# A change to a kernel

A Trainium2 kernel in Tile for eight cores. Each change is traced through the code before it is run; then its result is given, and at the end why.

## The inputs

From the reference program:

~~~python
D_MODEL = 1024
BATCH = 1
SEQ = 1024
DEPTH = 1
GRID_W = 64
CTX_LEN = 256
RET_HEADS = 8
RET_DK = 64
RET_DV = 64
RET_W = RET_HEADS * RET_DK
RET_VW = RET_HEADS * RET_DV
RET_CHUNK = 128
NA_HEADS = 8
NA_DH = 64
NA_W = NA_HEADS * NA_DH
NA_WIN_H = 8
NA_WIN_W = 16
D_FF = 4 * D_MODEL
ROPE_BASE = 10000.0
EPS = 1e-6
NEG_INF = -1e30
IN_COLS = 2 * RET_W + 2 * RET_VW + 3 * NA_W + 2 * D_MODEL
SPLIT_AT = (RET_W, 2 * RET_W, 2 * RET_W + RET_VW, 2 * RET_W + 2 * RET_VW,
            2 * RET_W + 2 * RET_VW + NA_W, 2 * RET_W + 2 * RET_VW + 2 * NA_W,
            2 * RET_W + 2 * RET_VW + 3 * NA_W)
kernel_name = 'hybrid_retention_natten_dit_block'
_drawn_inputs = setup_float32
def setup_float32(seed: int = 0) -> dict:
    key = jax.random.key(0)
    ks = jax.random.split(key, 18)
    def nrm(k, shape, s):
        return jax.random.normal(k, shape, jnp.float32) * s
    base_logit = jnp.asarray(np.log(2.0 ** (5 + np.arange(RET_HEADS)) - 1.0), jnp.float32)
    return {
        'x': nrm(ks[0], (BATCH, SEQ, D_MODEL), 1.0),
        'c': nrm(ks[1], (BATCH, D_MODEL), 1.0),
        'ctx': nrm(ks[2], (BATCH, CTX_LEN, D_MODEL), 1.0),
        'c_ctx': nrm(ks[3], (D_MODEL,), 1.0),
        'w_ada': nrm(ks[4], (DEPTH, D_MODEL, 6 * D_MODEL), 0.5 * D_MODEL ** -0.5),
        'b_ada': nrm(ks[5], (DEPTH, 6 * D_MODEL), 0.02),
        'norm_pre_mix': 1.0 + nrm(ks[6], (DEPTH, D_MODEL), 0.02),
        'norm_post_mix': 1.0 + nrm(ks[7], (DEPTH, D_MODEL), 0.02),
        'norm_pre_ffn': 1.0 + nrm(ks[8], (DEPTH, D_MODEL), 0.02),
        'norm_post_ffn': 1.0 + nrm(ks[9], (DEPTH, D_MODEL), 0.02),
        'w_in': nrm(ks[10], (DEPTH, D_MODEL, IN_COLS), D_MODEL ** -0.5),
        'ret_decay_logit': base_logit[None, None, :] + nrm(ks[11], (DEPTH, 2, RET_HEADS), 0.05),
        'w_ret_out': nrm(ks[12], (DEPTH, RET_VW, D_MODEL), RET_VW ** -0.5),
        'na_rpb': nrm(ks[13], (DEPTH, NA_HEADS, 2 * NA_WIN_H - 1, 2 * NA_WIN_W - 1), 0.02),
        'w_na_out': nrm(ks[14], (DEPTH, NA_W, D_MODEL), NA_W ** -0.5),
        'w_o': nrm(ks[15], (DEPTH, D_MODEL, D_MODEL), D_MODEL ** -0.5),
        'w_ff1': nrm(ks[16], (DEPTH, D_MODEL, D_FF), D_MODEL ** -0.5),
        'w_ff2': nrm(ks[17], (DEPTH, D_FF, D_MODEL), D_FF ** -0.5),
    }
def setup_float32(seed=0):
    import zlib
    import numpy as np
    out = dict(_drawn_inputs(seed))
    spreads = {}
    factors = {'norm_pre_mix': 4.958,
     'norm_post_mix': 22.74,
     'norm_pre_ffn': 30.889,
     'norm_post_ffn': 32.518,
     'na_rpb': 30.199}
    for name, (base, spread) in spreads.items():
        noise = np.random.default_rng([zlib.crc32(name.encode()), seed]).standard_normal(out[name].shape)
        drawn = base * np.exp(spread * noise) if base else spread * noise
        out[name] = __import__('jax').numpy.asarray(drawn.astype(out[name].dtype))
    for name, factor in factors.items():
        out[name] = (out[name] * factor).astype(out[name].dtype)
    return out
def setup_inputs():
    return {k: jnp.asarray(v).astype(jnp.bfloat16) for k, v in setup_float32(0).items()}
~~~

## The kernel

This version passes the check below. Parts that the changes do not touch are left out, as marked.

~~~python
import numpy as np
import ml_dtypes
import concourse.bass as bass
from concourse import mybir
from concourse.libnrt import PhysicalAddress, get_dma_mask_from_physical, logical_to_physical_core_id
BF = mybir.dt.bfloat16
F32 = mybir.dt.float32
ACTF = mybir.ActivationFunctionType
ALU = mybir.AluOpType
AX = mybir.AxisListType
GROUPS = [list(range(8))]
P = 128
BIG = 1e30
OFF = {
    "rbs": 51200,
    "xoT": 81920,
    "za": 141312,
    "ycat": 57856,
    "D": 49152,
    "every": 0,
    "w1_0": 0,
    "w1_1": 8192,
# ... lines 23 to 98 left out
def input_shard_spec():
    c8 = ("core_a", "core_b", "hbm")
    return {
        "na_rpb": (None, c8, None, None),
        "ret_decay_logit": (None, None, c8),
    }
def _tables():
# ... lines 106 to 114 left out
    cb = np.concatenate([cosd, sind], 1).astype(ml_dtypes.bfloat16)
    sel = np.repeat((np.arange(20)[:, None] % 10 == np.arange(10)[None, :]), P, 1).astype(ml_dtypes.bfloat16)
    A = np.maximum(idx[None, :] - idx[:, None], 0).astype(np.float32)
    B = np.maximum(idx[:, None] - idx[None, :], 0).astype(np.float32)
    E = np.where(idx[:, None] < 64, idx[None, :] + 1, P - idx[None, :]).astype(np.float32)
# ... lines 120 to 123 left out
    c0 = np.stack([np.maximum(c - 8, 0), c, np.minimum(c + 8, 16)], 1)
# ... lines 125 to 128 left out
    cf = np.concatenate([A, B, E, jr, cr, rm, cm], 1).astype(np.float32)
    return np.eye(P).astype(ml_dtypes.bfloat16), cb, cf, sel
def kernel(tc, ins, outs):
# ... lines 132 to 135 left out
    cb_d = nc.inline_tensor(cb_np)
    cf_d = nc.inline_tensor(cf_np)
    pad_d = nc.dram_tensor("rpb_pad", [P, 1120], BF)
# ... lines 139 to 145 left out
    def after(dma, inst):
        tc.add_manual_dep(dma.ins, inst.ins.name, sync_dep, reason="pace")
        return dma
# ... lines 149 to 154 left out
    ):
        def T(name, shape, dt):
            return mp.tile(shape, dt, name=name, offset=OFF[name])
        def big():
            return pp.tile([P, 1024], F32, name="big", tag="big")
        def mm():
            return pp.tile([P, 512], F32, name="mm", tag="mm")
        def tp():
            return pp.tile([P, 8, P], BF, name="tp", tag="tp")
        def tpf():
            return pp.tile([P, 512], F32, name="tpf", tag="tp")
        def flat(ap):
            return ap.rearrange("p a b -> p (a b)")
        cb = p.tile([P, cb_np.shape[1]], BF, name="cb")
        cf = p.tile([P, cf_np.shape[1]], F32, name="cf")
        identt = p.tile([P, P], BF, name="ident")
        ident = identt[:]
# ... lines 172 to 176 left out
        ag1 = p.tile([P, 8, 4], F32, name="ag1")
        m2 = p.tile([P, 8, 4], F32, name="m2")
        G = p.tile([P, 8, 256], BF, name="G")
        yT = p.tile([P, 8, P], BF, name="yT")
        xT = T("xT", [P, 8, 1024], BF)
        xcT = T("xcT", [P, 8, 256], BF)
        psg = p.tile([P, 8, 10], F32, name="psg")
        cc_cm = tc.collective(replica_groups=GROUPS, shared_outs=[ag1[:], m2[:], G[:], yT[:], xT[:], xcT[:], psg[:]], sems=9)
        cc = cc_cm.__enter__()
        def send(i, dst, src, **kw):
            return cc.remote_dma_broadcast_einops(dst, src, remote_sem=cc.sems[i], **kw)
        def recv(i, inc, dst):
            return cc.wait_inc(cc.sems[i], inc, acquire=[dst])
        v1 = T("v1", [16, P], BF)
        v1b = T("v1b", [24, P], BF)
        lg = p.tile([P, 2], BF, name="lg")
        rp = T("rp", [1, 1120], BF)
        ones = p.tile([P, P], BF, name="ones")
        nc.gpsimd.memset(ones[:], 1.0)
        neghalf = p.tile([P, 8], F32, name="neghalf")
# ... lines 197 to 207 left out
        w7 = T("w7", [P, 8, 7, 64], BF)
        def loadw(slot, s):
            return nc.sync.dma_start(out=w7[:, :, slot, :], in_=w_in4[:, :, s, bass.ds(pid * 64, 64)])
        xs = T("xs", [P, 10, P], BF)
# ... lines 212 to 217 left out
        def spin(n, w=512):
            d = big()
            for _ in range(n):
                nc.tensor.matmul(d[:, 0:w], lhsT=ones[:], rhs=ones[:].unsqueeze(1).to_broadcast([P, w // P, P]), start=True, stop=True)
        ssx = p.tile([P, 10], F32, name="ssx")
        rsx = p.tile([P, 10], F32, name="rsx")
        warm = p.tile([P, 1], F32, name="warm")
        nc.scalar.activation(out=warm[:], in_=ones[:, 0:1], func=ACTF.Tanh)
        spin(4)
        pv = tp()
        nc.tensor.transpose(pv[:, 0, 0:16], v1[:], ident[0:16, 0:16])
        spin(3)
        vc = p.tile([P, 40], F32, name="vc")
        nc.vector.tensor_copy(vc[:, 0:16], pv[:, 0, 0:16])
        th = p.tile([P, 16], F32, name="th")
        nc.scalar.activation(out=th[:], in_=vc[:, 0:16], func=ACTF.Tanh, scale=0.5)
        nc.vector.tensor_scalar(out=th[:], in0=th[:], scalar1=0.5, scalar2=0.5, op0=ALU.mult, op1=ALU.add)
        sil = p.tile([P, 16], F32, name="sil")
        nc.vector.tensor_tensor(out=sil[:], in0=th[:], in1=vc[:, 0:16], op=ALU.mult)
        sl = p.tile([P, 4, 8], BF, name="sl")
# ... lines 238 to 240 left out
        lf = p.tile([P, 2], F32, name="lf")
        ax = p.tile([P, 2], F32, name="ax")
        u = p.tile([P, 2], F32, name="u")
        nc.scalar.activation(out=ax[:], in_=lg[:], func=ACTF.Abs)
        nc.scalar.activation(out=u[:], in_=ax[:], func=ACTF.Exp, scale=-1.0)
        nc.vector.tensor_scalar(out=u[:], in0=u[:], scalar1=1.0, scalar2=None, op0=ALU.add)
        nc.scalar.activation(out=ax[:], in_=u[:], func=ACTF.Ln)
        nc.vector.tensor_scalar(out=lf[:], in0=lg[:], scalar1=0.0, scalar2=None, op0=ALU.min)
        nc.scalar.activation(out=warm[:], in_=ones[:, 0:1], func=ACTF.Tanh)
        pa = mm()
        for j in range(2):
            for k in range(8):
                nc.tensor.matmul(pa[:, 4 * j:4 * j + 4], lhsT=wada1[:, k, j * P:(j + 1) * P], rhs=sl[:, :, k], start=(k == 0), stop=(k == 7))
        pas = p.tile([P, 8], F32, name="pas")
        nc.vector.tensor_copy(pas[:], pa[:, 0:8])
        pav = pas[:].rearrange("p (j l) -> p j l", l=4)
        am = p.tile([P, 2, 2], F32, name="am")
        am_ = nc.vector.tensor_tensor(out=am[:], in0=pav[:, :, 0:2], in1=pav[:, :, 2:4], op=ALU.add)
        n_ = send(0, ag1[:], flat(am[:]), repeat="R p c -> S p R c")
        recv(0, n_, ag1[:])
        after(loadw(4, 6), am_)
        loadw(5, 0)
        loadw(6, 3)
        nc.sync.dma_start(out=rp[:, 4 * 48 + 16:19 * 48 + 16].rearrange("o (r k) -> o r k", k=48)[:, :, 0:31], in_=ins["na_rpb"][0, 0].unsqueeze(0))
        spin(5)
        xsT = T("xsT", [P, 10, P], BF)
        for b0, b1 in ((0, 8), (8, 10)):
            pt = tp()
            for b in range(b0, b1):
                nc.tensor.transpose(pt[:, b - b0, :], xs[:, b, :], ident)
            nc.vector.tensor_copy(xsT[:, b0:b1], pt[:, 0:b1 - b0, :])
        pst = p.tile([P, 10], F32, name="pst")
        for b in range(10):
            sq = wk.tile([P, P], BF, name="sqs", tag="sq" if b < 6 else "gp")
            if b < 6:
                nc.scalar.activation(out=sq[:], in_=xs[:, b, :], func=ACTF.Square, scale=1.0 / 32, accum_out=pst[:, b:b + 1])
            else:
                nc.vector.tensor_tensor_reduce(out=sq[:], in0=xs[:, b, :], in1=xs[:, b, :], scale=1.0 / 1024, scalar=0.0, op0=ALU.mult, op1=ALU.add, accum_out=pst[:, b:b + 1])
        def share(i, dst, src):
            recv(i, send(i, dst, src, repeat="R p c -> S p R c"), dst)
        share(4, xT[:, :, 0:256], flat(xsT[:, 0:2]))
        share(6, psg[:], pst[:])
        share(5, xT[:, :, 256:640], flat(xsT[:, 2:5]))
        share(7, xT[:, :, 640:1024], flat(xsT[:, 5:8]))
        share(8, xcT[:], flat(xsT[:, 8:10]))
        pv = tp()
        nc.tensor.transpose(pv[:, 0, 0:24], v1b[:], ident[0:24, 0:24])
        nc.vector.tensor_copy(vc[:, 16:40], pv[:, 0, 0:24])
        spin(7)
        lv = p.tile([P, 1], F32, name="lv")
        ln8 = p.tile([P, 1], F32, name="ln8")
        tmp = wk.tile([P, P], F32, name="mtmp", tag="sw")
        tmp2 = wk.tile([P, P], F32, name="mtmp2", tag="sw")
        dmask = p.tile([P, P], BF, name="dmask")
        qdec = p.tile([P, P], BF, name="qdec")
        g128 = p.tile([P, 1], F32, name="g128")
        kd = p.tile([P, 6], F32, name="kd")
        kde = p.tile([P, 6], F32, name="kde")
        nc.vector.memset(ln8[:], float(-np.log(8.0)))
        w1v = ins["w_ff1"][0].rearrange("(k p) f -> p k f", p=P)
        w2v = ins["w_ff2"][0].rearrange("(k p) f -> p k f", p=P)
        w1 = {}
        w2 = {}
        pace = []
        def paced(dma):
            if len(pace) > 1:
                after(dma, pace[-2])
            pace.append(dma)
            return dma
        def loadw1(i):
            w1[i] = T(f"w1_{i}", [P, 8, 512], BF)
            return paced(nc.sync.dma_start(out=w1[i][:], in_=w1v[:, :, i * 512:(i + 1) * 512]))
        def loadw2(n, q):
            w2[n, q] = T(f"w2_{n}{q}", [P, 8, 512], BF)
            return paced(nc.sync.dma_start(out=w2[n, q][:], in_=w2v[:, q * 8:q * 8 + 8, n * 512:(n + 1) * 512]))
        tk = T("tk", [P, 8, 5, 64], BF)
        wf = T("wf", [P, 8, 7, 64], BF)
        wc = T("wc", [P, 8, 5, 64], BF)
        wgf = T("wgf", [P, 8, 256], BF)
        bb = p.tile([P, 320], BF, name="bb")
        def tokproj(t):
            if t < 2:
                ps = ptk[:, t * 512:t * 512 + 512]
            else:
                ps = mm()
            for k in range(8):
                nc.tensor.matmul(ps[:, 0:320], lhsT=xT[:, k, t * P:(t + 1) * P], rhs=flat(wf[:, k, 2:7, :]), start=(k == 0), stop=(k == 7))
            return ps
        def tokevac(t, ps):
            nc.vector.scalar_tensor_tensor(out=flat(tk[:, t]), in0=ps[:, 0:320], scalar=rsx[:, t:t + 1], in1=bb[:], op0=ALU.mult, op1=ALU.add)
        qst = T("qst", [P, 1024], BF)
        kst = T("kst", [P, 1024], BF)
        kcst = p.tile([P, 256], BF, name="kcst")
        sg = p.tile([P, 8, 64], BF, name="sg")
        tg = wk.tile([P, 8, 64], BF, name="tg", tag="gp")
        qk = T("qk", [P, 8, 3, 64], BF)
        kw = T("kw", [P, 8, 2, 64], BF)
        def rope(hf):
            s = slice(hf * 4, hf * 4 + 4)
            sw = wk.tile([P, 4, 2, 64], BF, name="sw", tag="sw")
            for h0, h1 in ((0, 32), (32, 0)):
                nc.vector.tensor_tensor(out=sw[:, :, :, h0:h0 + 32], in0=tk[:, s, 0:4:3, h1:h1 + 32],
                                        in1=sind[:, s, h0:h0 + 32].unsqueeze(2).to_broadcast([P, 4, 2, 32]), op=ALU.mult)
            nc.vector.tensor_tensor(out=qk[:, s, 0:2], in0=tk[:, s, 0:4:3, :], in1=cosd[:, s].unsqueeze(2).to_broadcast([P, 4, 2, 64]), op=ALU.mult)
            nc.vector.tensor_tensor(out=qk[:, s, 0:2], in0=qk[:, s, 0:2], in1=sw[:], op=ALU.add)
            nc.scalar.copy(out=qk[:, s, 2], in_=qk[:, s, 1])
        qkt = {}
        def qkproj(n):
            w = 512 if n < 2 else 256
            ps = mm()
            for k in range(8):
                nc.tensor.matmul(ps[:, 0:w], lhsT=flat((wf if n < 2 else wc)[:, k, 0:2, :]),
                                 rhs=xT[:, k, n * 512:(n + 1) * 512] if n < 2 else xcT[:, k, :], start=(k == 0), stop=(k == 7))
            tt = qkt[n] = wk.tile([P, 512], F32, name="tt", tag="sb")
            nc.vector.tensor_tensor(out=tt[:, 0:w], in0=ps[:, 0:w], in1=rbs[:, n * 512:n * 512 + w], op=ALU.mult)
            kd_ = kst[:, n * 512:(n + 1) * 512] if n < 2 else kcst[:]
            nc.scalar.activation(out=kd_[64:128], in_=tt[64:128, 0:w], func=ACTF.Identity, bias=bt[64:128, n // 2:n // 2 + 1])
            if n < 2:
                s = slice(n * 512, (n + 1) * 512)
                nc.scalar.activation(out=qst[0:64, s].rearrange("p (C r c) -> p r C c", C=4, r=8), in_=tt[0:64, :].rearrange("p (r C c) -> p r C c", C=4, r=8),
                                     func=ACTF.Identity, scale=-0.125, bias=bq[:, 0:1])
                nc.gpsimd.tensor_copy(qst[64:128, s], qst[0:64, s])
        def klow(n):
            w = 512 if n < 2 else 256
            kd_ = kst[:, n * 512:(n + 1) * 512] if n < 2 else kcst[:]
            nc.vector.scalar_tensor_tensor(out=kd_[0:64], in0=qkt[n][64:128, 0:w], scalar=bt[64:128, n // 2:n // 2 + 1], in1=kd_[64:128], op0=ALU.add, op1=ALU.subtract)
        rhl = p.tile([P, 2, 10], BF, name="rhl")
        rsT = p.tile([20, P], BF, name="rsT")
        rbs = T("rbs", [P, 1280], F32)
        def row_rstd():
            nc.vector.tensor_copy(rhl[:, 0, :], rsx[:])
            nc.vector.tensor_tensor(out=rhl[:, 1, :], in0=rsx[:], in1=rhl[:, 0, :], op=ALU.subtract)
        def row_rstd_t():
            prs = tp()
            nc.tensor.transpose(prs[0:20, 0, :], flat(rhl[:]), ident)
            nc.vector.tensor_copy(rsT[:], prs[0:20, 0, :])
        def row_bcast():
            rb = [big(), big()]
            for t in range(10):
                nc.tensor.matmul(rb[t // 8][:, t % 8 * P:(t % 8 + 1) * P], lhsT=sel[:, t, :], rhs=rsT[:], start=True, stop=True)
            nc.scalar.copy(out=rbs[:, 0:1024], in_=rb[0][:])
            nc.scalar.copy(out=rbs[:, 1024:1280], in_=rb[1][:, 0:256])
        m1 = p.tile([P, 2, 16], F32, name="m1")
        amul = p.tile([P, 2, 8], F32, name="amul")
        shb = p.tile([P, 2, 8], BF, name="shb")
        nc.vector.tensor_tensor(out=m1[:].rearrange("p l g -> p g l"), in0=ag1[:].rearrange("p r (j l) -> p (r j) l", l=2),
                                in1=vc[:, 24:40].unsqueeze(2).to_broadcast([P, 16, 2]), op=ALU.add)
        nc.vector.scalar_tensor_tensor(out=amul[:], in0=m1[:, :, 8:16], scalar=1.0, in1=vc[:, 16:24].unsqueeze(1).to_broadcast([P, 2, 8]), op0=ALU.add, op1=ALU.mult)
        shb_ = nc.vector.tensor_copy(shb[:], m1[:, :, 0:8])
        after(loadw(0, 4), shb_)
        loadw(1, 5)
        nc.sync.dma_start(out=cb[:], in_=cb_d[:])
        sel = T("D", [20, 10, P], BF)
        nc.sync.dma_start(out=flat(sel[:]), in_=sel_d[:])
        nc.sync.dma_start(out=cf[:], in_=cf_d[:])
        nc.sync.dma_start(out=pad_d[:], in_=rp[:].unsqueeze(1).to_broadcast([1, P, 1120]))
        rt = T("rt", [P, 16, 48], BF)
        wg = T("wg", [P, 8, 256], BF)
        nc.sync.dma_start(out=wg[:], in_=w_in[:, :, bass.ds(pid * 256 + 3584, 256)])
        v2 = T("v2", [28, P], BF)
        nc.sync.dma_start(out=v2[24:28, :], in_=ins["b_ada"][0][bass.ds(pid * 512 + 2048, 512)].rearrange("(k p) -> k p", p=P))
        for j, nm in enumerate(("norm_post_mix", "norm_pre_ffn", "norm_post_ffn")):
            nc.sync.dma_start(out=v2[8 * j:8 * j + 8, :], in_=ins[nm][0].rearrange("(k p) -> k p", p=P))
        pda = pad_d[:]
        src = bass.AP(pda.tensor, pda.offset + 7 * 48 + 15, [[16 * 1120 - 48, 8], [1119, 16], [1, 768]])
        nc.sync.dma_start(out=flat(rt[:]), in_=src)
        wada2 = T("wada2", [P, 8, 512], BF)
        nc.sync.dma_start(out=wada2[:], in_=w_ada[:, :, bass.ds(pid * 512 + 2048, 512)])
        wm = T("wm", [P, 8, 1024], BF)
        paced(nc.sync.dma_start(out=wm[0:64], in_=ins["w_ret_out"][0].rearrange("(h p) f -> p h f", p=64)))
        paced(nc.sync.dma_start(out=wm[64:128], in_=ins["w_na_out"][0].rearrange("(h p) f -> p h f", p=64)))
        msk = T("msk", [P, 512], BF)
        nc.gpsimd.memset(msk[:], 1.0)
        nc.gpsimd.memset(msk[:].rearrange("p (e s) -> p e s", s=8)[:, :, 0], 0.0)
        for k in range(8):
            nc.vector.tensor_scalar(out=wf[:, k, 2:7, :], in0=w7[:, k, 2:7, :], scalar1=amul[:, 0, k:k + 1], scalar2=None, op0=ALU.mult)
        def bias_row(w, l, n):
            ps = mm()
            for k in range(8):
                nc.tensor.matmul(ps[:, 0:n], lhsT=shb[:, l, k:k + 1].to_broadcast([P, P]), rhs=w(k), start=(k == 0), stop=(k == 7))
            return ps
        pb = mm()
        for s_ in (slice(2, 5), slice(5, 7)):
            o = pb[0:2, (s_.start - 2) * 64:(s_.stop - 2) * 64]
            for k in range(8):
                nc.tensor.matmul(o, lhsT=shb[:, :, k], rhs=flat(w7[:, k, s_, :]), start=(k == 0), stop=(k == 7))
        pbs = p.tile([2, 320], BF, name="pbs")
        nc.scalar.copy(out=pbs[:], in_=pb[0:2, 0:320])
        pbb = big()
        bbc = p.tile([P, 192], BF, name="bbc")
        for l, (o, n) in enumerate(((0, 320), (512, 192))):
            nc.tensor.matmul(pbb[:, o:o + n], lhsT=ident[0:2, l:l + 1].to_broadcast([2, P]), rhs=pbs[:, 0:n], start=True, stop=True)
        nc.scalar.copy(out=bb[:], in_=pbb[:, 0:320])
        gtab = T("gtab", [P, 512], F32)
        def decays():
            nc.gpsimd.tensor_tensor(out=kd[:, 0:2], in0=jr, in1=lf[:], op=ALU.mult)
            nc.gpsimd.tensor_tensor(out=kd[:, 2:6].rearrange("p (a b) -> p a b", b=2), in0=cr.rearrange("p (a b) -> p a b", b=2),
                                    in1=lf[:].unsqueeze(1).to_broadcast([P, 2, 2]), op=ALU.mult)
            nc.gpsimd.tensor_scalar(out=tmp[:], in0=tA, scalar1=lf[:, 0:1], scalar2=None, op0=ALU.mult)
            nc.gpsimd.tensor_scalar(out=tmp2[:], in0=tB, scalar1=lf[:, 1:2], scalar2=None, op0=ALU.mult)
            nc.gpsimd.tensor_tensor(out=tmp[:], in0=tmp[:], in1=tmp2[:], op=ALU.add)
        def decay_exps():
            nc.scalar.activation(out=kde[:], in_=kd[:], func=ACTF.Exp, bias=ln8[:, 0:1])
            nc.scalar.activation(out=dmask[:], in_=tmp[:], func=ACTF.Exp, bias=ln8[:, 0:1])
            nc.scalar.activation(out=qdec[:], in_=tE, func=ACTF.Exp, scale=lv[:, 0:1])
            nc.scalar.activation(out=g128[:], in_=lv[:], func=ACTF.Exp, scale=128.0)
        qfb = T("qfb", [P, 8, P], BF)
        qbb = T("qbb", [P, 8, P], BF)
        nc.gpsimd.tensor_tensor(out=lf[:], in0=lf[:], in1=ax[:], op=ALU.subtract)
        nc.gpsimd.tensor_copy(lv[0:64, :], lf[0:64, 0:1])
        nc.gpsimd.tensor_copy(lv[64:128, :], lf[64:128, 1:2])
        nc.gpsimd.memset(qfb[64:128], 0.0)
        nc.gpsimd.memset(qbb[0:64], 0.0)
        nc.vector.tensor_reduce(out=ssx[:], in_=psg[:].rearrange("p r t -> p t r"), axis=AX.X, op=ALU.add)
        nc.gpsimd.tensor_scalar(out=rsx[:], in0=ssx[:], scalar1=1e-6, scalar2=None, op0=ALU.add)
        for c0, c1 in ((0, 2), (2, 10)):
            nc.gpsimd.tensor_tensor(out=rsx[:, c0:c1], in0=rsx[:, c0:c1], in1=neghalf[:, 0:c1 - c0], op=ALU.pow)
        nc.scalar.copy(out=bbc[:], in_=pbb[:, 512:704])
        decays()
        decay_exps()
        def fold_gates(k):
            nc.gpsimd.tensor_tensor(out=wgf[:, k:k + 4, :], in0=wg[:, k:k + 4, :], in1=amul[:, 0, k:k + 4].unsqueeze(2).to_broadcast([P, 4, 256]), op=ALU.mult)
        fold_gates(0)
        fold_gates(4)
        nbr = []
        for v in range(2):
            nb = T(f"nb{v}", [P, 12, 48], BF)
            nc.gpsimd.tensor_tensor(out=nb[:], in0=rm[:, v].unsqueeze(2).to_broadcast([P, 12, 48]), in1=rt[:, 4 - 4 * v:16 - 4 * v, :], op=ALU.subtract)
            nbr.append(nb)
        def bias_table(i):
            v, u = i % 3, 16 - 8 * (i % 3)
            nc.gpsimd.tensor_tensor(out=nbias[i][:, 0:384].rearrange("p (j k) -> p j k", k=32), in0=nbr[i // 3][:, :, u:u + 32],
                                    in1=cm[:, v].unsqueeze(1).to_broadcast([P, 12, 32]), op=ALU.add)
        for i in range(3):
            bias_table(i)
        gv = p.tile([P, 28], F32, name="gv")
        am2 = p.tile([P, 4], F32, name="am2")
        def fold_ctx(k0):
            for k in range(k0, k0 + 4):
                nc.vector.tensor_scalar(out=wc[:, k], in0=w7[:, k, 0:5, :], scalar1=amul[:, 1, k:k + 1], scalar2=None, op0=ALU.mult)
        def fold_qk(k0):
            for k in range(k0, k0 + 4):
                nc.vector.tensor_scalar(out=wf[:, k, 0:2, :], in0=w7[:, k, 0:2, :], scalar1=amul[:, 0, k:k + 1], scalar2=None, op0=ALU.mult)
        ptk = big()
        pst_ = [tokproj(t) for t in range(4)]
        for t in range(8):
            tokevac(t, pst_[t])
            if t == 1:
                row_rstd()
            if t < 4:
                pst_.append(tokproj(t + 4))
            if t in (4, 5):
                fold_qk(4 * t - 16)
            if t == 5:
                rope(0)
            if t == 6:
                fold_ctx(0)
                row_rstd_t()
        CS = (0, 8, 24, 32)
        vw = [T(f"vw{i}", [P, 2, 4, 64], BF) for i in range(2)]
        wo = T("wo", [P, 8, 1024], BF)
        wov = ins["w_o"][0].rearrange("(k p) f -> p k f", p=P)
        xown = p.tile([P, 1024], BF, name="xown")
        xoT = T("xoT", [P, 8, P], BF)
        for c in range(4):
            if c == 2:
                paced(nc.sync.dma_start(out=wo[:, 0:4, :], in_=wov[:, 0:4, :]))
            for q in range(4):
                p0 = q % 2 * 64 + CS[c]
                nc.sync.dma_start(out=vw[c // 2][q * 32:(q + 1) * 32, c % 2], in_=tk[p0:p0 + 32, q // 2:8:2, 2, :])
        paced(nc.sync.dma_start(out=wo[:, 4:8, :], in_=wov[:, 4:8, :]))
        nc.sync.dma_start(out=xown[:], in_=x[bass.ds(pid * P, P), :])
        loadw1(0)
        nc.sync.dma_start(out=xoT[:], in_=xT[:, :, bass.ds(pid * P, P)])
        loadw1(1)
        pbt = mm()
        for k in range(8):
            nc.tensor.matmul(pbt[:, 0:2], lhsT=flat(w7[:, k, 0:2, :]), rhs=shb[:, :, k], start=(k == 0), stop=(k == 7))
        row_bcast()
        fold_ctx(4)
        bt = p.tile([P, 2], F32, name="bt")
        nc.vector.tensor_copy(bt[:], pbt[:, 0:2])
        bq = p.tile([64, 1], F32, name="bq")
        nc.vector.tensor_scalar(out=bq[:], in0=bt[0:64, 0:1], scalar1=-0.125, scalar2=None, op0=ALU.mult)
        rope(1)
        pv2 = tp()
        nc.tensor.transpose(pv2[:, 0, 0:28], v2[:], ident[0:28, 0:28])
        nc.vector.tensor_copy(gv[:], pv2[:, 0, 0:28])
        qT = T("qT", [P, 8, P], BF)
        kT = T("kT", [64, 8, P], BF)
        qkproj(0)
        pk = tp()
        for c in range(8):
            nc.tensor.transpose(pk[0:64, c, :], qk[:, c, 0, :], ident)
        bias_table(3)
        bias_table(4)
        qkproj(1)
        klow(0)
        pq = tp()
        for c in range(8):
            nc.tensor.transpose(pq[:, c, :], flat(qk[:, c, 1:3, :]), ident)
        qkproj(2)
        klow(1)
        klow(2)
        nc.scalar.copy(out=kT[:], in_=pk[0:64])
        rsxh = p.tile([P, 8], F32, name="rsxh")
        rinv = p.tile([P, 8], F32, name="rinv")
        dgi = T("dgi", [P, 8, P], BF)
        nc.vector.tensor_scalar(out=rsxh[:], in0=rsx[:, 0:8], scalar1=0.5, scalar2=None, op0=ALU.mult)
        nc.vector.scalar_tensor_tensor(out=rinv[:], in0=ssx[:, 0:8], scalar=1e-6, in1=rsx[:, 0:8], op0=ALU.add, op1=ALU.mult)
        ycat = T("ycat", [P, 8, P], BF)
        gs = T("gs", [P, 8, 256], BF)
        def gates(t, ps=None, k1=8):
            k0 = 0
            if ps is None:
                ps = mm()
                nc.tensor.matmul(ps[:, 0:256], lhsT=dgi[:, t, :], rhs=bbg[:], start=True, stop=False)
            else:
                k0 = 6
            for k in range(k0, k1):
                nc.tensor.matmul(ps[:, 0:256], lhsT=xT[:, k, t * P:(t + 1) * P], rhs=wgf[:, k, :], start=False, stop=(k == 7))
            return ps if k1 < 8 else nc.scalar.activation(out=gs[:, t, :], in_=ps[:, 0:256], func=ACTF.Tanh, scale=rsxh[:, t:t + 1])
        nap = {}
        def na_scores(t):
            q_ = qst[:, t * P:(t + 1) * P]
            S = big()
            nc.tensor.matmul(S[:, 0:384], lhsT=q_, rhs=kst[:].rearrange("p (r c) -> p r c", c=64)[:, t // 4 * 4:t // 4 * 4 + 12, CS[t % 4]:CS[t % 4] + 32], start=True, stop=True)
            for h in range(2):
                nc.tensor.matmul(S[:, 384 + h * P:512 + h * P], lhsT=q_, rhs=kcst[:, h * P:(h + 1) * P], start=True, stop=True)
            nap[t] = S
        def na_softmax(t):
            S, w = nap[t], 640
            sb = wk.tile([P, 640], F32, name="sb", tag="sb")
            mn = wk.tile([P, 1], F32, name="mn", tag="mn", bufs=4)
            nc.vector.tensor_tensor_reduce(out=sb[:], in0=S[:, 0:w], in1=nbias[t // 4 * 3 + (0, 1, 1, 2)[t % 4]][:],
                                           scale=1.0, scalar=3e38, op0=ALU.add, op1=ALU.min, accum_out=mn[:])
            pr = wk.tile([P, 640], BF, name="pr", tag="pr")
            sm = wk.tile([P, 1], F32, name="sm", tag="sm", bufs=4)
            nc.scalar.activation(out=pr[:], in_=sb[:], func=ACTF.Exp, scale=-1.0, bias=mn[:, 0:1], accum_out=sm[:])
            nap[t] = (pr, sm)
        def na_transpose(t):
            pr, sm = nap[t]
            pt = tp()
            for j in range(5):
                nc.tensor.transpose(pt[:, j, :], pr[:, j * P:(j + 1) * P], ident)
            prT = wk.tile([P, 5, P], BF, name="prT", tag="prT")
            if t % 2 == 0:
                nc.vector.tensor_copy(prT[:], pt[:, 0:5, :])
            else:
                nc.scalar.copy(out=prT[:], in_=pt[:, 0:5, :])
            rc = wk.tile([P, 1], F32, name="rc", tag="rc", bufs=4)
            nc.vector.reciprocal(out=rc[:], in_=sm[:])
            nap[t] = (prT, rc)
        def na_values(t):
            prT, rc = nap[t]
            on_ = mm()
            for j in range(5):
                vv = vw[t % 4 // 2][:, t % 2, t // 4 + j, :] if j < 3 else ck[:, j - 3, 2, :]
                nc.tensor.matmul(on_[:, 0:64], lhsT=prT[:, j, :], rhs=vv, start=(j == 0), stop=(j == 4))
            nc.vector.tensor_scalar(out=ycat[:, t, 64:128], in0=on_[:, 0:64], scalar1=rc[:, 0:1], scalar2=None, op0=ALU.mult)
        def ada_second():
            pa2 = tpf()
            for j in range(4):
                for k in range(8):
                    nc.tensor.matmul(pa2[:, 2 * j:2 * j + 2], lhsT=wada2[:, k, j * P:(j + 1) * P], rhs=sl[:, 0:4:2, k], start=(k == 0), stop=(k == 7))
            pa2v = pa2[:, 0:8].rearrange("p (j l) -> p j l", l=2)
            nc.vector.tensor_tensor(out=am2[:], in0=pa2v[:, :, 0], in1=gv[:, 24:28], op=ALU.add)
            nc.vector.tensor_tensor(out=am2[:], in0=am2[:], in1=pa2v[:, :, 1], op=ALU.add)
            n = send(1, m2[:], am2[:], repeat="R p c -> S p R c")
            loadw2(1, 2)
            loadw2(1, 3)
            return n
        bbg = p.tile([P, 256], BF, name="bbg")
        pbg = bias_row(lambda k: wg[:, k, :], 0, 256)
        nc.scalar.copy(out=bbg[:], in_=pbg[:, 0:256])
        nc.scalar.copy(out=qT[:], in_=pq[:])
        for h in (0, 4):
            nc.gpsimd.tensor_tensor(out=dgi[:, h:h + 4, :], in0=ident.unsqueeze(1).to_broadcast([P, 4, P]), in1=rinv[:, h:h + 4].unsqueeze(2).to_broadcast([P, 4, P]), op=ALU.mult)
        bias_table(5)
        na_scores(0)
        na_scores(1)
        na_softmax(0)
        na_softmax(1)
        for j in range(2):
            nc.vector.tensor_scalar(out=kw[:, :, j, :], in0=qk[:, :, 0, :], scalar1=kde[:, j:j + 1], scalar2=None, op0=ALU.mult)
        nc.scalar.mul(gtab[:], msk[:], g128[:, 0:1])
        nM = ada_second()
        ck = p.tile([P, 2, 3, 64], BF, name="ck")
        for t in range(2):
            ps = mm()
            for k in range(8):
                nc.tensor.matmul(ps[:, 0:192], lhsT=xcT[:, k, t * P:(t + 1) * P], rhs=flat(wc[:, k, 2:5, :]), start=(k == 0), stop=(k == 7))
            nc.vector.scalar_tensor_tensor(out=flat(ck[:, t]), in0=ps[:, 0:192], scalar=rsx[:, 8 + t:9 + t], in1=bbc[:], op0=ALU.mult, op1=ALU.add)
        ckw = T("ckw", [P, 2, 2, 64], BF)
        nc.gpsimd.tensor_tensor(out=ckw[:], in0=ck[:, :, 0, :].unsqueeze(2).to_broadcast([P, 2, 2, 64]),
                                in1=kde[:, 2:6].rearrange("p (t j) -> p t j", j=2).unsqueeze(3).to_broadcast([P, 2, 2, 64]), op=ALU.mult)
        loadw1(3)
        for q_, h in ((qfb, slice(0, 64)), (qbb, slice(64, 128))):
            nc.gpsimd.tensor_tensor(out=q_[h], in0=qT[h], in1=qdec[h].unsqueeze(1).to_broadcast([64, 8, P]), op=ALU.mult)
        nc.scalar.activation(out=tg[:], in_=tk[:, :, 4, :], func=ACTF.Tanh, scale=0.5)
        nc.gpsimd.tensor_scalar(out=tg[:], in0=tg[:], scalar1=1.0, scalar2=None, op0=ALU.add)
        nc.gpsimd.tensor_tensor(out=sg[:], in0=tg[:], in1=tk[:, :, 4, :], op=ALU.mult)
        Rb = T("Rb", [P, 512], BF)
        Rs = Rb[:].rearrange("p (e s) -> p s e", s=8)
        def ret_states():
            pss = tpf()
            pse = pss[:].rearrange("p (e s) -> p s e", s=8)
            for t in range(2):
                nc.tensor.matmul(pse[:, 0, :], lhsT=flat(ckw[:, t]), rhs=ck[:, t, 1, :], start=(t == 0), stop=(t == 1))
            for c in range(7):
                nc.tensor.matmul(pse[0:64, c + 1, :], lhsT=kw[:, c, 0, :], rhs=tk[:, c, 1, :], start=True, stop=True)
                nc.tensor.matmul(pse[64:128, c + 1, :], lhsT=kw[:, 7 - c, 1, :], rhs=tk[:, 7 - c, 1, :], start=True, stop=True)
            nc.vector.tensor_tensor_scan(out=Rb[:], data0=gtab[:], data1=pss[:], initial=0.0, op0=ALU.mult, op1=ALU.add)
        m2f = m2[:].rearrange("p r j -> p (r j)")
        amul2 = p.tile([P, 8], F32, name="amul2")
        gg = p.tile([P, 2, 8], BF, name="gg")
        GT = p.tile([P, 1024], BF, name="gt")
        def second_modulation():
            nc.vector.scalar_tensor_tensor(out=amul2[:], in0=m2f[:, 16:24], scalar=1.0, in1=gv[:, 8:16], op0=ALU.add, op1=ALU.mult)
            nc.vector.tensor_tensor(out=gg[:, 0, :], in0=m2f[:, 0:8], in1=gv[:, 0:8], op=ALU.mult)
            nc.vector.tensor_tensor(out=gg[:, 1, :], in0=m2f[:, 24:32], in1=gv[:, 16:24], op=ALU.mult)
        def ff_x_operand():
            xa = wk.tile([P, 8, 129], BF, name="xa", tag="sb")
            nc.gpsimd.tensor_tensor(out=xa[:, :, 0:128], in0=xoT[:], in1=amul2[:].unsqueeze(2).to_broadcast([P, 8, P]), op=ALU.mult)
            nc.gpsimd.tensor_copy(xa[:, :, 128], m2f[:, 8:16])
            return xa
        def ff_x(xa):
            pA = big()
            fx = wk.tile([P, 2, 2, 129], F32, name="fx", tag="sb")
            for j in range(4):
                o = pA[:, j // 2 * 512 + j % 2 * 129:j // 2 * 512 + j % 2 * 129 + 129]
                for k in range(8):
                    nc.tensor.matmul(o, lhsT=w1[0][:, k, j * P:(j + 1) * P], rhs=xa[:, k, :], start=(k == 0), stop=(k == 7))
            for h in range(2):
                nc.scalar.copy(out=fx[:, h], in_=pA[:, h * 512:h * 512 + 258].rearrange("p (j c) -> p j c", j=2))
            return fx
        def gate_rows():
            for n in range(2):
                ps = mm()
                for b in range(4):
                    nc.tensor.matmul(ps[:, b * P:(b + 1) * P], lhsT=gg[:, 0, 4 * n + b:4 * n + b + 1].to_broadcast([P, P]), rhs=ident, start=True, stop=True)
                nc.scalar.copy(out=GT[:, n * 512:(n + 1) * 512], in_=ps[:])
        At = T("At", [P, 8, P], BF)
        osq = T("osq", [P, 8, 64], F32)
        on = T("on", [P, 8, 64], BF)
        ors = p.tile([P, 8], F32, name="ors")
        oss = p.tile([P, 8], F32, name="oss")
        def ret_scores(h):
            pA = tpf()
            for c in range(4):
                nc.tensor.matmul(pA[:, c * P:(c + 1) * P], lhsT=kT[:, 4 * h + c, :], rhs=qT[0:64, 4 * h + c, :], start=True, stop=True)
            nc.vector.tensor_tensor(out=At[:, 4 * h:4 * h + 4], in0=pA[:].rearrange("p (c i) -> p c i", i=P), in1=dmask[:].unsqueeze(1).to_broadcast([P, 4, P]), op=ALU.mult)
        def ret_values():
            po = tpf()
            for c in range(8):
                o = po[:, c * 64:(c + 1) * 64]
                nc.tensor.matmul(o, lhsT=At[:, c, :], rhs=tk[:, c, 1, :], start=True, stop=False)
                nc.tensor.matmul(o, lhsT=qfb[:, c, :], rhs=Rs[:, c, :], start=False, stop=False)
                nc.tensor.matmul(o, lhsT=qbb[:, c, :], rhs=Rs[:, 7 - c, :], start=False, stop=True)
            pov = po[:].rearrange("p (c e) -> p c e", e=64)
            nc.vector.tensor_tensor(out=on[:], in0=pov, in1=sg[:], op=ALU.mult)
            nc.scalar.activation(out=osq[:], in_=pov, func=ACTF.Square, scale=0.25)
        ysb = T("ysb", [P, 8, P], BF)
        def y_na(py, t0, t1, copy):
            R, c0, c1 = t0 // 4, t0 % 4, (t1 - 1) % 4 + 1
            o = flat(ysb[64:128, 4 * R:4 * R + 4]).rearrange("p (r C c) -> p C r c", C=4, c=16)[:, c0:c1]
            return copy(out=o, in_=py[64:128, t0:t1, :].rearrange("p C (r c) -> p C r c", c=16))
# ... lines 708 to 760 left out
        ssxo = p.tile([P, 1], F32, name="ssxo")
        sq = wk.tile([P, 1024], BF, name="sq", tag="sq")
# ... lines 763 to 765 left out
        mt = wk.tile([P, 1024], BF, name="mt", tag="sq")
        mT = wk.tile([P, 8, P], BF, name="mT", tag="sq")
        yps = [mm(), mm(), tpf()]
        Y = [slice(0, 512), slice(512, 768), slice(768, 1024)]
        def merge(q):
            s = slice(q * 256, (q + 1) * 256)
            pRN = big()
            pR, pN2 = pRN[:, 0:512], pRN[:, 512:1024]
            for h in range(8):
                nc.tensor.matmul(pR[:, 0:256], lhsT=yT[0:64, h, :], rhs=wm[0:64, h, s], start=(h == 0), stop=(h == 7))
                nc.tensor.matmul(pN2[:, 0:256], lhsT=yT[64:128, h, :], rhs=wm[64:128, h, s], start=(h == 0), stop=(h == 7))
            ma = wk.tile([P, 256], BF, name="ma", tag="pr")
            nc.vector.scalar_tensor_tensor(out=ma[:], in0=Gf[:, s], scalar=1.0, in1=pR[:, 0:256], op0=ALU.add, op1=ALU.mult)
            mb = wk.tile([P, 256], BF, name="mb", tag="prT")
            nc.vector.scalar_tensor_tensor(out=mb[:], in0=Gf[:, 1024 + q * 256:1024 + (q + 1) * 256], scalar=1.0, in1=pN2[:, 0:256], op0=ALU.add, op1=ALU.mult)
            nc.vector.tensor_tensor(out=mt[:, s], in0=ma[:], in1=mb[:], op=ALU.add)
        def merge_t(q):
            pt = tp()
            for b in range(2):
                nc.tensor.transpose(pt[:, b, :], mt[:, (q * 2 + b) * P:(q * 2 + b + 1) * P], ident)
            nc.scalar.mul(mT[:, q * 2:q * 2 + 2, :], pt[:, 0:2, :], 0.5)
        def merge_o(q, ns=(0, 1, 2)):
            for k in range(2 * q, 2 * q + 2):
                for n in ns:
                    nc.tensor.matmul(yps[n][:, 0:Y[n].stop - Y[n].start], lhsT=mT[:, k, :], rhs=wo[:, k, Y[n]], start=(k == 0), stop=(k == 7))
# ... lines 791 to 804 left out
        zt = [pp.tile([P, 16, P], BF, name=f"zt{h}", tag="big") for h in range(2)]
        def z_transpose(h):
            for b in range(4):
                nc.tensor.transpose(zt[h][:, b, :], zb[:, (4 * h + b) * P:(4 * h + b + 1) * P], ident)
        def z_evac(h):
            nc.vector.tensor_copy(za[:, 4 * h:4 * h + 4], zt[h][:, 0:4])
        def rstd(o, ss, tag):
            v = p.tile([P, 1], F32, name="v" + tag)
            nc.gpsimd.tensor_scalar(out=v[:], in0=ss[:, 0:1], scalar1=ss[:, 1:2], scalar2=1e-6, op0=ALU.add, op1=ALU.add)
            nc.gpsimd.tensor_tensor(out=o[:], in0=v[:], in1=neghalf[:, 0:1], op=ALU.pow)
            return v
        def square(src, s, acc):
            sq2 = wk.tile([P, 1024], BF, name="sq2", tag="sq")
            nc.scalar.activation(out=sq2[:, 0:s.stop - s.start], in_=src[:, s], func=ACTF.Square, scale=1.0 / 32, accum_out=acc)
        H = [slice(0, 512), slice(512, 1024)]
        x1 = T("xr", [P, 1024], BF)
        zb = T("zb", [P, 1024], BF)
        ssy = p.tile([P, 3], F32, name="ssy")
        zz = p.tile([P, 2], F32, name="zz")
        xz = p.tile([P, 1], F32, name="xz")
        ssz = p.tile([P, 1], F32, name="ssz")
        rsy = p.tile([P, 1], F32, name="rsy")
        rsz = p.tile([P, 1], F32, name="rsz")
        def gate_y(n):
            nc.vector.tensor_tensor(out=zb[:, Y[n]], in0=yps[n][:, 0:Y[n].stop - Y[n].start], in1=GT[:, Y[n]], op=ALU.mult)
        def square_y(n):
            square(yps[n], slice(0, Y[n].stop - Y[n].start), ssy[:, n:n + 1])
# ... lines 832 to 846 left out
        def ff_z(j):
            for k in range(8):
                nc.tensor.matmul(pP[:, j * P:(j + 1) * P], lhsT=w1[0][:, k, j * P:(j + 1) * P], rhs=za[:, k, :], start=(k == 0), stop=(k == 7))
# ... lines 850 to 853 left out
        r2 = p.tile([P, 1], F32, name="r2")
        nc.vector.reciprocal(out=r2[:], in_=vy[:])
        sx = wk.tile([P, P], BF, name="sx", tag="prT")
# ... lines 857 to 861 left out
        dz = p.tile([P, 2, P], BF, name="dz")
# ... lines 863 to 878 left out
        rr = p.tile([P, 2, P], BF, name="rr")
        nc.scalar.copy(out=rr[:], in_=pP[:, 512:768].rearrange("p (i c) -> p i c", i=2))
# ... lines 881 to 883 left out
        KO = (0, 4, 1, 5, 2, 6, 3, 7)
        for q in range(1, 8):
            r = wk.tile([P, 512], BF, name="r", tag="pr")
# ... lines 887 to 904 left out
            if q == 1:
                t2 = wk.tile([P, 4, P], F32, name="t2", tag="sb")
# ... lines 907 to 910 left out
                r0 = wk.tile([P, 4, P], BF, name="r0", tag="pr")
# ... lines 912 to 916 left out
        rs2 = p.tile([P, 1], F32, name="rs2")
        ss2 = p.tile([P, 1], F32, name="ss2")
# ... lines 919 to 924 left out
        def ffn2(g, n, c, ps, f0=0, f1=32):
            for f in range(f0, f1):
                nc.tensor.matmul(ps[:, c * 64:(c + 1) * 64], lhsT=w2[n, f // 8][:, f % 8, c * P:(c + 1) * P], rhs=hid[f // 4][:, f % 4, g * 64:(g + 1) * 64],
                                 start=(f == 0), stop=(f == 31))
        def gate2(g, n, ps):
            psv = ps[:, 0:256].rearrange("p (c t) -> p c t", t=64)
            b = slice(4 * n, 4 * n + 4)
            nc.scalar.activation(out=sqT[:, g, b], in_=psv, func=ACTF.Square, scale=1.0 / 32)
            nc.vector.tensor_tensor(out=zT[:, g, b], in0=psv, in1=gg[:, 1, b].unsqueeze(2).to_broadcast([P, 4, 64]), op=ALU.mult)
        def rows(g, n, pt, pss):
            t = slice(g * 64, g * 64 + 64)
            for c in range(4):
                nc.tensor.matmul(pss[t, n:n + 1], lhsT=sqT[:, g, 4 * n + c, :], rhs=ones[:, 0:1], start=(c == 0), stop=(c == 3))
            for c in range(4):
                nc.tensor.transpose(pt[t, 4 * n + c, :], zT[:, g, 4 * n + c, :], ident)
        def finish(g, pt, pss):
            t = slice(g * 64, g * 64 + 64)
            nc.vector.tensor_scalar(out=ss2[t], in0=pss[t, 0:1], scalar1=pss[t, 1:2], scalar2=1e-6, op0=ALU.add, op1=ALU.add)
            nc.gpsimd.tensor_tensor(out=rs2[t], in0=ss2[t], in1=neghalf[t, 0:1], op=ALU.pow)
            nc.vector.scalar_tensor_tensor(out=fin[t, H[0]], in0=flat(pt[t, 0:4, :]), scalar=rs2[t, 0:1], in1=x1[t, H[0]], op0=ALU.mult, op1=ALU.add)
            nc.scalar.mul(flat(zT[t, g, 0:8, :]), flat(pt[t, 4:8, :]), rs2[t, 0:1])
            nc.vector.tensor_tensor(out=fin[t, H[1]], in0=flat(zT[t, g, 0:8, :]), in1=x1[t, H[1]], op=ALU.add)
            nc.sync.dma_start(out=out_v[t, 0], in_=fin[t])
# ... lines 948 to 966 left out
        with tc.collective(replica_groups=GROUPS, shared_outs=[every[:]], sems=4) as cc:
            pts = [tp(), tp()]
            psss = [big(), big()]
            def half(g, n, ps, c0, c1):
                for c in range(c0, c1):
                    ffn2(g, n, c, ps)
# ... lines 973 to 997 left out
~~~

## The check

Each version is built for the chip and then run in the instruction-level simulator with its race detector on. The run must end, and the outputs must be finite and agree with the reference within bounds. A version can fail by a data race, a semaphore race, a deadlock, NaN or inf, wrong values, a read of memory that it has not written, or a refusal by the build. The simulator fills memory that was never written with NaN and refuses most reads of bytes that still belong to an earlier tile. Tile gives a tile its slot at its first write; tiles of one tag take their slots in the order in which the code first writes them, while other ready work may be reordered; a deadlock over slots is found when the kernel is built.

## Change 1, to the kernel above

~~~diff
--- before.py
+++ after.py
@@ -289,8 +289,8 @@
         spin(7)
         lv = p.tile([P, 1], F32, name="lv")
         ln8 = p.tile([P, 1], F32, name="ln8")
-        tmp = wk.tile([P, P], F32, name="mtmp", tag="sw")
-        tmp2 = wk.tile([P, P], F32, name="mtmp2", tag="sw")
+        tmp = wk.tile([P, P], F32, name="mtmp", tag="gp")
+        tmp2 = wk.tile([P, P], F32, name="mtmp2", tag="gp")
         dmask = p.tile([P, P], BF, name="dmask")
         qdec = p.tile([P, P], BF, name="qdec")
         g128 = p.tile([P, 1], F32, name="g128")
@@ -387,23 +387,23 @@
                                 in1=vc[:, 24:40].unsqueeze(2).to_broadcast([P, 16, 2]), op=ALU.add)
         nc.vector.scalar_tensor_tensor(out=amul[:], in0=m1[:, :, 8:16], scalar=1.0, in1=vc[:, 16:24].unsqueeze(1).to_broadcast([P, 2, 8]), op0=ALU.add, op1=ALU.mult)
         shb_ = nc.vector.tensor_copy(shb[:], m1[:, :, 0:8])
-        after(loadw(0, 4), shb_)
+        after(nc.sync.dma_start(out=pad_d[:], in_=rp[:].unsqueeze(1).to_broadcast([1, P, 1120])), shb_)
+        loadw(0, 4)
         loadw(1, 5)
-        nc.sync.dma_start(out=cb[:], in_=cb_d[:])
+        nc.sync.dma_start(out=cf[:], in_=cf_d[:])
         sel = T("D", [20, 10, P], BF)
         nc.sync.dma_start(out=flat(sel[:]), in_=sel_d[:])
-        nc.sync.dma_start(out=cf[:], in_=cf_d[:])
-        nc.sync.dma_start(out=pad_d[:], in_=rp[:].unsqueeze(1).to_broadcast([1, P, 1120]))
         rt = T("rt", [P, 16, 48], BF)
+        pda = pad_d[:]
+        src = bass.AP(pda.tensor, pda.offset + 7 * 48 + 15, [[16 * 1120 - 48, 8], [1119, 16], [1, 768]])
+        nc.sync.dma_start(out=flat(rt[:]), in_=src)
+        nc.sync.dma_start(out=cb[:], in_=cb_d[:])
         wg = T("wg", [P, 8, 256], BF)
         nc.sync.dma_start(out=wg[:], in_=w_in[:, :, bass.ds(pid * 256 + 3584, 256)])
         v2 = T("v2", [28, P], BF)
         nc.sync.dma_start(out=v2[24:28, :], in_=ins["b_ada"][0][bass.ds(pid * 512 + 2048, 512)].rearrange("(k p) -> k p", p=P))
         for j, nm in enumerate(("norm_post_mix", "norm_pre_ffn", "norm_post_ffn")):
             nc.sync.dma_start(out=v2[8 * j:8 * j + 8, :], in_=ins[nm][0].rearrange("(k p) -> k p", p=P))
-        pda = pad_d[:]
-        src = bass.AP(pda.tensor, pda.offset + 7 * 48 + 15, [[16 * 1120 - 48, 8], [1119, 16], [1, 768]])
-        nc.sync.dma_start(out=flat(rt[:]), in_=src)
         wada2 = T("wada2", [P, 8, 512], BF)
         nc.sync.dma_start(out=wada2[:], in_=w_ada[:, :, bass.ds(pid * 512 + 2048, 512)])
         wm = T("wm", [P, 8, 1024], BF)
@@ -412,8 +412,10 @@
         msk = T("msk", [P, 512], BF)
         nc.gpsimd.memset(msk[:], 1.0)
         nc.gpsimd.memset(msk[:].rearrange("p (e s) -> p e s", s=8)[:, :, 0], 0.0)
-        for k in range(8):
+        for k in range(6):
             nc.vector.tensor_scalar(out=wf[:, k, 2:7, :], in0=w7[:, k, 2:7, :], scalar1=amul[:, 0, k:k + 1], scalar2=None, op0=ALU.mult)
+        for k in range(6, 8):
+            nc.scalar.mul(wf[:, k, 2:7, :], w7[:, k, 2:7, :], amul[:, 0, k:k + 1])
         def bias_row(w, l, n):
             ps = mm()
             for k in range(8):
@@ -426,11 +428,6 @@
                 nc.tensor.matmul(o, lhsT=shb[:, :, k], rhs=flat(w7[:, k, s_, :]), start=(k == 0), stop=(k == 7))
         pbs = p.tile([2, 320], BF, name="pbs")
         nc.scalar.copy(out=pbs[:], in_=pb[0:2, 0:320])
-        pbb = big()
-        bbc = p.tile([P, 192], BF, name="bbc")
-        for l, (o, n) in enumerate(((0, 320), (512, 192))):
-            nc.tensor.matmul(pbb[:, o:o + n], lhsT=ident[0:2, l:l + 1].to_broadcast([2, P]), rhs=pbs[:, 0:n], start=True, stop=True)
-        nc.scalar.copy(out=bb[:], in_=pbb[:, 0:320])
         gtab = T("gtab", [P, 512], F32)
         def decays():
             nc.gpsimd.tensor_tensor(out=kd[:, 0:2], in0=jr, in1=lf[:], op=ALU.mult)
@@ -446,22 +443,18 @@
             nc.scalar.activation(out=g128[:], in_=lv[:], func=ACTF.Exp, scale=128.0)
         qfb = T("qfb", [P, 8, P], BF)
         qbb = T("qbb", [P, 8, P], BF)
+        nc.vector.tensor_reduce(out=ssx[:], in_=psg[:].rearrange("p r t -> p t r"), axis=AX.X, op=ALU.add)
+        nc.gpsimd.tensor_scalar(out=rsx[:], in0=ssx[:], scalar1=1e-6, scalar2=None, op0=ALU.add)
+        for c0, c1 in ((0, 2), (2, 10)):
+            nc.gpsimd.tensor_tensor(out=rsx[:, c0:c1], in0=rsx[:, c0:c1], in1=neghalf[:, 0:c1 - c0], op=ALU.pow)
         nc.gpsimd.tensor_tensor(out=lf[:], in0=lf[:], in1=ax[:], op=ALU.subtract)
         nc.gpsimd.tensor_copy(lv[0:64, :], lf[0:64, 0:1])
         nc.gpsimd.tensor_copy(lv[64:128, :], lf[64:128, 1:2])
         nc.gpsimd.memset(qfb[64:128], 0.0)
         nc.gpsimd.memset(qbb[0:64], 0.0)
-        nc.vector.tensor_reduce(out=ssx[:], in_=psg[:].rearrange("p r t -> p t r"), axis=AX.X, op=ALU.add)
-        nc.gpsimd.tensor_scalar(out=rsx[:], in0=ssx[:], scalar1=1e-6, scalar2=None, op0=ALU.add)
-        for c0, c1 in ((0, 2), (2, 10)):
-            nc.gpsimd.tensor_tensor(out=rsx[:, c0:c1], in0=rsx[:, c0:c1], in1=neghalf[:, 0:c1 - c0], op=ALU.pow)
-        nc.scalar.copy(out=bbc[:], in_=pbb[:, 512:704])
         decays()
-        decay_exps()
         def fold_gates(k):
             nc.gpsimd.tensor_tensor(out=wgf[:, k:k + 4, :], in0=wg[:, k:k + 4, :], in1=amul[:, 0, k:k + 4].unsqueeze(2).to_broadcast([P, 4, 256]), op=ALU.mult)
-        fold_gates(0)
-        fold_gates(4)
         nbr = []
         for v in range(2):
             nb = T(f"nb{v}", [P, 12, 48], BF)
@@ -473,6 +466,8 @@
                                     in1=cm[:, v].unsqueeze(1).to_broadcast([P, 12, 32]), op=ALU.add)
         for i in range(3):
             bias_table(i)
+        fold_gates(0)
+        fold_gates(4)
         gv = p.tile([P, 28], F32, name="gv")
         am2 = p.tile([P, 4], F32, name="am2")
         def fold_ctx(k0):
@@ -482,20 +477,38 @@
             for k in range(k0, k0 + 4):
                 nc.vector.tensor_scalar(out=wf[:, k, 0:2, :], in0=w7[:, k, 0:2, :], scalar1=amul[:, 0, k:k + 1], scalar2=None, op0=ALU.mult)
         ptk = big()
-        pst_ = [tokproj(t) for t in range(4)]
+        pst_ = [tokproj(0)]
+        pbb = big()
+        bbc = p.tile([P, 192], BF, name="bbc")
+        for l, (o, n) in enumerate(((0, 320), (512, 192))):
+            nc.tensor.matmul(pbb[:, o:o + n], lhsT=ident[0:2, l:l + 1].to_broadcast([2, P]), rhs=pbs[:, 0:n], start=True, stop=True)
+        nc.scalar.copy(out=bb[:], in_=pbb[:, 0:320])
+        nc.scalar.copy(out=bbc[:], in_=pbb[:, 512:704])
+        pst_ += [tokproj(t) for t in range(1, 4)]
+        pbt = tpf()
+        bt = p.tile([P, 2], F32, name="bt")
+        bq = p.tile([64, 1], F32, name="bq")
         for t in range(8):
             tokevac(t, pst_[t])
             if t == 1:
                 row_rstd()
-            if t < 4:
-                pst_.append(tokproj(t + 4))
-            if t in (4, 5):
-                fold_qk(4 * t - 16)
+            if 2 <= t < 6:
+                pst_.append(tokproj(t + 2))
+            if t == 2:
+                row_rstd_t()
+            if t in (3, 4):
+                fold_qk(4 * t - 12)
+            if t == 4:
+                row_bcast()
+                decay_exps()
+                for k in range(8):
+                    nc.tensor.matmul(pbt[:, 0:2], lhsT=flat(w7[:, k, 0:2, :]), rhs=shb[:, :, k], start=(k == 0), stop=(k == 7))
+            if t == 4:
+                rope(0)
             if t == 5:
-                rope(0)
-            if t == 6:
+                nc.vector.tensor_copy(bt[:], pbt[:, 0:2])
+                nc.vector.tensor_scalar(out=bq[:], in0=bt[0:64, 0:1], scalar1=-0.125, scalar2=None, op0=ALU.mult)
                 fold_ctx(0)
-                row_rstd_t()
         CS = (0, 8, 24, 32)
         vw = [T(f"vw{i}", [P, 2, 4, 64], BF) for i in range(2)]
         wo = T("wo", [P, 8, 1024], BF)
@@ -513,19 +526,8 @@
         loadw1(0)
         nc.sync.dma_start(out=xoT[:], in_=xT[:, :, bass.ds(pid * P, P)])
         loadw1(1)
-        pbt = mm()
-        for k in range(8):
-            nc.tensor.matmul(pbt[:, 0:2], lhsT=flat(w7[:, k, 0:2, :]), rhs=shb[:, :, k], start=(k == 0), stop=(k == 7))
-        row_bcast()
+        rope(1)
         fold_ctx(4)
-        bt = p.tile([P, 2], F32, name="bt")
-        nc.vector.tensor_copy(bt[:], pbt[:, 0:2])
-        bq = p.tile([64, 1], F32, name="bq")
-        nc.vector.tensor_scalar(out=bq[:], in0=bt[0:64, 0:1], scalar1=-0.125, scalar2=None, op0=ALU.mult)
-        rope(1)
-        pv2 = tp()
-        nc.tensor.transpose(pv2[:, 0, 0:28], v2[:], ident[0:28, 0:28])
-        nc.vector.tensor_copy(gv[:], pv2[:, 0, 0:28])
         qT = T("qT", [P, 8, P], BF)
         kT = T("kT", [64, 8, P], BF)
         qkproj(0)
@@ -613,6 +615,9 @@
         bbg = p.tile([P, 256], BF, name="bbg")
         pbg = bias_row(lambda k: wg[:, k, :], 0, 256)
         nc.scalar.copy(out=bbg[:], in_=pbg[:, 0:256])
+        pv2 = tp()
+        nc.tensor.transpose(pv2[:, 0, 0:28], v2[:], ident[0:28, 0:28])
+        nc.vector.tensor_copy(gv[:], pv2[:, 0, 0:28])
         nc.scalar.copy(out=qT[:], in_=pq[:])
         for h in (0, 4):
             nc.gpsimd.tensor_tensor(out=dgi[:, h:h + 4, :], in0=ident.unsqueeze(1).to_broadcast([P, 4, P]), in1=rinv[:, h:h + 4].unsqueeze(2).to_broadcast([P, 4, P]), op=ALU.mult)
~~~

### Trace

1. Hunks in order.
   - `tmp`, `tmp2`: wk tag "sw" to "gp".
   - DMA list: the `pad_d` write goes first and carries the `after(..., shb_)` edge; `cf` moves before `sel`; the `rt` read moves up; `cb` moves behind it.
   - `wf[:, k, 2:7]` for k = 6, 7 moves from VectorE to ScalarE.
   - `pbb`, `bb`, `bbc` move behind `tokproj(0)`.
   - `ssx`/`rsx` move before the `lf` work; `decay_exps()` moves to t == 4; `fold_gates` goes behind `bias_table(0..2)`.
   - Token loop: tokproj lookahead 2, with `row_rstd_t`, `row_bcast`, `pbt` (now `tpf()`), `rope(0)`, `bt`, `bq` inside it.
   - `rope(1)` goes before `fold_ctx(4)`; `pv2`/`gv` move behind `bbg`.

2. Tag "gp". Its users are the four `sqs` tiles with b >= 6 (256 B), `tmp` and `tmp2` (512 B) and `tg` (8*64*2 = 1024 B). The slot maximum stays 1024 B; "sw" keeps 4*2*64*2 = 1024 B. Are there two slots? `tmp` and `tmp2` had to live together under "sw" for the add in `decays()`, and neither tag passes `bufs`, so both take the wk default, which must be at least 2. `tg` is first written by `nc.scalar.activation(out=tg[:]...)`, after `decay_exps` has read `tmp`. The order sqs, tmp, tmp2, tg has no cycle.

3. DMA order. `pad_d` is written from `rp`, whose `na_rpb` DMA was issued earlier. `rt` then reads `pad_d` through a hand-built AP. The Trainium skill's DMA page says a queue does not order a write against a later DMA's read, so does anything order this pair? `pda = pad_d[:]` and `bass.AP(pda.tensor, ...)` name the same DRAM tensor, as in the earlier order, where the pair likewise sat on one sync queue and the DMAs between them supplied no wait. An order accepted by the race detector there must come from the tracked dependency on that tensor, and that is formed from the same write and read here. `loadw(0, 4)` loses only a pacing edge: it fills slot 0 of `w7` from an input, and its readers wait through the tile.

4. New ScalarE operand. `nc.scalar.mul(wf[:, k, 2:7, :], w7[:, k, 2:7, :], amul[:, 0, k:k + 1])` uses a [P,1] F32 scale; `nc.scalar.mul(gtab[:], msk[:], g128[:, 0:1])` is the same form. k = 0..5 and 6..7 cover all eight, so each tokproj reads a written `wf`.

5. Tag "big", two banks per tile. First writes run: `ptk` (tokproj 0), `pbb`, then `rb[0]`, `rb[1]` at t == 4. `ptk` holds tokproj 0 in columns 0:512 and tokproj 1 in 512:1024, one bank each, last read by tokevac(1). `pbb` ends with the `bb` and `bbc` copies on ScalarE, which precede the `rbs` copies there. With two slots, `rb[0]` and `rb[1]` need the releases that tokevac(1) and `bbc` give, both earlier. `bb` exists in code before tokevac(0) reads it.

6. Tokproj loop by hand. `pst_` has entries 0..3 before it; t=2 appends 4, t=3 appends 5, t=4 appends 6, t=5 appends 7. tokevac(4) at t=4 finds entry 4, and tokevac(7) finds entry 7. On "mm", tiles 2 and 3 take two slots after `pb` is freed by `pbs`; tokproj(4) needs tokevac(2), which comes first in that same trip. tokproj(7) needs tokevac(5). No wait points forward.

7. Row rstd chain. `row_rstd()` at t=1 fills `rhl`; `row_rstd_t()` at t=2 transposes it and fills `rsT`; `row_bcast()` at t=4 reads `rsT` and `sel`. `sel` ("D") spans 49152 to 51712 and `rbs` 51200 to 56320, so 512 B overlap. Can ScalarE write `rbs` while matmuls 8 and 9 still read `sel`? The function's inner order is unchanged and the first `rbs` write must wait for `sel`'s release; those two matmuls depend on no `rbs` copy, so that wait is met. Tiles read between the new and old places of `row_bcast` (`xT`, `wf`, `tk`, `w7` among them) are read after the old place too, so likely none shares bytes with `rbs`.

8. Tag "tp". `pbt` is created before `prs` but first written at t == 4, so slots go prs, pbt, pk, pq, pv2, pa2. prs is freed by the `rsT` copy at t=2, pbt by the `bt` copy at t=5. pk then pq follow. With two slots pv2 needs pk's release, the `kT` copy, printed earlier than the `bbg` copy; pa2 needs the release of pv2 or of pq, the `gv` copy or the `qT` copy, both printed before `ada_second()`. In-order PE has nothing behind pv2 that the `kT` copy needs.

9. Readers of moved values. `bt`, `bq` are written at t=5, before `qkproj(0)`. `gv` is written before `ada_second` reads `gv[:, 24:28]`. `kde` and `g128` come before `kw` and `gtab`; `dmask` and `qdec` before their uses. `decay_exps` waits on gpsimd's `decays()`, and gpsimd waits there on DMA and VectorE only. `rope(0)` at t=4 reads `tk` 0..3, all evacuated. `fold_qk(4 * t - 12)` gives k0 = 0 and 4; `fold_ctx(0)`, `fold_ctx(4)` complete `wc` before `qkproj(2)`.

10. Early `qk` write. `rope(1)` now precedes `fold_ctx(4)`, the last reader of `w7`. Could `qk` overlay `w7`? The passing order already wrote `qk` in `rope(0)` while `fold_ctx` reads of `w7` remained, so they cannot share bytes.

11. `v2` now lives until the later `pv2`. First writes newly inside its life are `qst`, `kst`, `kT` and, unless already written, tables from `bias_table(3)`, `bias_table(4)`. If one lay over `v2`'s 256 B, a wait cycle could arise. The OFF entries deciding this are left out, so no fault is claimed. `w1_0` and `w1_1` were loaded before the old place, and `ycat`, `dgi` come after or lie untouched.

12. `fold_gates` after `bias_table`: `wg` is read again by `pbg` later, and `wgf` was formerly written while `rt` was live, so neither order collides.

13. Weighing. No printed line gives a race, a forward slot wait or an unwritten read. The riskiest new access is the `pv2` transpose of `v2` with its later slot; the `kT` copy from `pk`, printed earlier, closes the slot side, while the byte side rests on unseen offsets. The forecast is a pass.

Verdict before the run: it passes the check (chance of passing: 83 in 100).

### Result

The version passed the check.

## Why change 1 passed

A near version deadlocked:

~~~text
concourse.bass_interp.DeadlockException: Deadlock detected!
Tile mm_453 (needed by I-454, InstMatmult from kernel.py::327) is waiting for a slot of tag 'mm' (without tag= or offset=, a tile's tag is its name) of pool 'psum' (bufs=2); all of that tag's slots are held by mm_428, mm_441.
If the tiles on a line above must be live at the same time, raise bufs= for their tag or give some of them another tag.
Core 0, ins I-455, InstMatmult from kernel.py::327 deadlocked waiting for instruction I-454, InstMatmult from kernel.py::327 to start in instruction I-455
[cut]
~~~

From that version to this one:

~~~diff
--- before.py
+++ after.py
@@ -493,11 +493,11 @@
             if t == 1:
                 row_rstd()
-            if t < 4:
-                pst_.append(tokproj(t + 4))
+            if 2 <= t < 6:
+                pst_.append(tokproj(t + 2))
             if t == 2:
                 row_rstd_t()
             if t in (3, 4):
                 fold_qk(4 * t - 12)
-            if t == 3:
+            if t == 4:
                 row_bcast()
                 decay_exps()
~~~

The tightest spot is the loop's PE and VectorE order around `row_rstd_t()`. Tag "mm" has two slots (the message: bufs=2), and a tokproj tile keeps its slot until its `tokevac`.

In the near version `if t < 4: pst_.append(tokproj(t + 4))` put tokproj(4), (5) and (6) before the transpose of `row_rstd_t()` at t == 2. On VectorE, tokevac(2) is followed by the copy to `rsT`, which needs that transpose. tokproj(5) needs the slot that tokevac(3) frees, and tokevac(3) stands after the copy: a cycle. The message names a third "mm" tile, mm_453, waiting while mm_428 and mm_441 hold both slots. Line 327, counted from the first hunk header, is the matmul of `tokproj`. The tile ids step by 13 and then by 12, which is what the code's tiles and instructions give from tokproj(3) to (4) and from (4) to (5). So this is tokproj(5) waiting on (3) and (4).

Here `if 2 <= t < 6` puts only tokproj(4), of the loop's own tokproj calls, before the transpose, and the slot it takes is freed by tokevac(2), which stands before the `rsT` copy. The other changed line, `row_bcast()` from t == 3 to t == 4, stands behind tokproj(5) and tokevac(3) in both versions, so it plays no part in this cycle. Each later tokproj(t + 2) likewise follows the tokevac(t) that frees its slot. The original kernel also used t + 4, but called `row_rstd_t()` at t == 6, after every tokproj and tokevac(6). The rule comes from the code's order and the message's slot count. Such a deadlock yields no program for a chip.

The trace in hindsight. The forecast was right. Step 6 decided it: tokproj(4) needs tokevac(2), and tokproj(7) needs tokevac(5), both printed earlier. It did not join this to step 7's `rsT` copy, the VectorE wait that turns a forward slot wait into a cycle, and step 13 named `pv2` as riskiest instead. No step that bears on this deadlock is false. Step 9's "DMA and VectorE only" holds for the lines of `decays()`; the `lf` subtraction before it also reads `ax`, which ScalarE's Ln writes, but that Ln stands far earlier in ScalarE's code than `decay_exps()`. Recounted: `sel` ends at 51712, `rbs` at 56320, the overlap is 512 B, and `pv2` does take the slot of `pk`. Steps 2, 5, 6 and 8 took two slots for "gp", "big", "mm" and "tp" without the pool lines, which are left out; the message's bufs=2 for pool 'psum' bears this out for the PSUM tags, whose tile calls pass no `bufs`. Step 11 rested on left-out OFF entries. The pass settles in the simulator the bytes of `v2`, the `pad_d` to `rt` order and the early `rbs`; on a chip these are not run.

To carry over. Where each engine issues in the order written, as under `tc.manual_schedule()`, and a transpose and its VectorE copy move into a loop whose matmuls run ahead on a two-slot PSUM tag, list both engines' orders and check that every matmul printed before the transpose takes a slot freed by an evacuation printed before the copy.
